# A change to a kernel

A Trainium2 kernel in raw Bass. Each change is traced through the code before it is run; then its result is given, and at the end why.

## The inputs

From the reference program:

~~~python
D_MODEL = 1024
BATCH = 1
SEQ = 256
DEPTH = 2
N_EVEN = (DEPTH + 1) // 2
N_ODD = DEPTH // 2
A_WIDTH = D_MODEL // 2
A_GROUP = 128
A_GROUPS = A_WIDTH // A_GROUP
A_CHUNK = 128
LN_EPS = 1e-5
B_WIDTH = D_MODEL // 2
B_HEAD = 64
B_HEADS = B_WIDTH // B_HEAD
LORA_W = 64
LORA_A = 64
LORA_G = 128
GN_EPS = 64e-5
SHIFT_W = 3 * B_WIDTH + LORA_W + LORA_A + LORA_G
EVEN_IN = 2 * A_WIDTH + SHIFT_W
C_HEAD = 64
C_HEADS = D_MODEL // C_HEAD
C_PATTERNS = ((128, 1), (512, 4), (2048, 16))
Q_BLOCK = 128
NEG_INF = -1e30
D_FF = 2816
CONV_WIDTH = 3
RMS_EPS = 1e-6
N_EVEN_2 = (DEPTH + 1) // 2
N_ODD_2 = DEPTH // 2
N_SUB = 3
FFN_RES = 0.5
D_FF_2 = ((8 * D_MODEL // 3 + 127) // 128) * 128
POOL_WINDOWS = (2, 4, 8, 16)
POOL_GROUPS = len(POOL_WINDOWS)
POOL_DIM = D_MODEL // 2
POOL_GROUP_DIM = POOL_DIM // POOL_GROUPS
D_SSM = D_MODEL
SSD_HEADDIM = 64
SSD_HEADS = D_SSM // SSD_HEADDIM
SSD_GROUPS = 2
D_STATE = 128
CONV_K = 4
CONV_DIM = D_SSM + 2 * SSD_GROUPS * D_STATE
def setup_inputs(seed=0):
    out = dict(first_inputs(seed))
    for name, value in second_inputs(seed + 1).items():
        if name != "x":
            out[name + "_2"] = value
    for name, value in third_inputs(seed + 2).items():
        if name != "x":
            out[name + "_3"] = value
    return out
def setup_inputs(seed=0):
    import zlib
    import numpy as np
    out = dict(_drawn_inputs(seed))
    spreads = {}
    factors = {'ev_ln_g': 5.213,
     'ev_ln_b': 4.75,
     'ev_b_s': 3.521,
     'ev_w2': 6.523,
     'ev_a0': 2.914,
     'ev_k_k': 8.0,
     'ev_k_a': 6.025,
     'ev_gn_g': 6.441,
     'ev_gn_b': 5.47,
     'od_norm': 8.0,
     'pool_scale_2': 5.388,
     'ssd_conv_b_2': 6.823,
     'ssd_d_2': 6.97,
     'ssd_norm_g_2': 3.486,
     'mla_q_norm_g_2': 8.0,
     'mla_kv_norm_g_2': 7.605,
     'gla_out_norm_3': 3.205,
     'conv_b_3': 4.033}
    for name, (base, spread) in spreads.items():
        noise = np.random.default_rng([zlib.crc32(name.encode()), seed]).standard_normal(out[name].shape)
        drawn = base * np.exp(spread * noise) if base else spread * noise
        out[name] = jnp.asarray(drawn.astype(out[name].dtype))
    for name, factor in factors.items():
        out[name] = (out[name] * factor).astype(out[name].dtype)
    return out
~~~

## The kernel

This version passes the check below. Parts that the changes do not touch are left out, as marked.

~~~python
from contextlib import ExitStack
import numpy as np
import concourse.bass as bass
from concourse import mybir
F32 = mybir.dt.float32
F32R = mybir.dt.float32r
I32 = mybir.dt.int32
ALU = mybir.AluOpType
ACT = mybir.ActivationFunctionType
P = 128
T = 256
NCH = T // P
D = 1024
KD = D // P
DFF = 2816
KF = DFF // P
TILES = 16
UNIT = TILES * P
SLOTS = 3
HALF_E = float(np.exp(-0.5))
STREAM = [
# ... lines 22 to 28 stand in the diff
BASE = {}
UNITS = 0
for _n, _k, _c in STREAM:
    BASE[_n] = UNITS
    UNITS += _c
VECS = [
# ... lines 35 to 57 left out
def shape_constants():
# ... lines 59 to 72 left out
    tt, kk = np.arange(T)[:, None], np.arange(T)[None, :]
# ... lines 74 to 78 left out
    rot = np.zeros((P, P))
# ... lines 80 to 99 left out
class Steps:
# ... lines 101 to 107 left out
    def at(self, name):
        return self.known[name] if self.known is not None else 1
def three_blocks(nc, dram, out, counts):
    S = Steps(counts)
    stack = ExitStack()
    with stack:
        def sb(name, shape, dt=F32):
            return stack.enter_context(nc.sbuf_tensor(name, shape, dt))
        def sem(name):
            return stack.enter_context(nc.semaphore(name))
        ring = sb("ring", [P, SLOTS, UNIT])
        w_hi = sb("w_hi", [P, SLOTS, UNIT], F32R)
        w_lo = sb("w_lo", [P, SLOTS, UNIT], F32R)
        x = sb("x", [P, KD, T])
        hf = sb("hf", [P, KD, T])
# ... lines 123 to 125 left out
        rstd = sb("rstd", [P, T])
# ... lines 127 to 133 left out
        with ExitStack() as over:
# ... lines 135 to 138 left out
            g_hi = over.enter_context(nc.sbuf_tensor("g_hi", [P, KF, T], F32R))
            g_lo = over.enter_context(nc.sbuf_tensor("g_lo", [P, KF, T], F32R))
        with ExitStack() as over:
            over.enter_context(nc.sbuf_tensor("below", [P, mixed_size - 8 * T], F32))
            e_hi = over.enter_context(nc.sbuf_tensor("e_hi", [P, 4, T], F32R))
            e_lo = over.enter_context(nc.sbuf_tensor("e_lo", [P, 4, T], F32R))
        with ExitStack() as over:
            p_hi = over.enter_context(nc.sbuf_tensor("p_hi", [P, KD, T], F32R))
            over.enter_context(nc.sbuf_tensor("below_a", [P, T], F32))
            a_hi = over.enter_context(nc.sbuf_tensor("a_hi", [P, 4, T], F32R))
            a_lo = over.enter_context(nc.sbuf_tensor("a_lo", [P, 4, T], F32R))
            over.enter_context(nc.sbuf_tensor("below_p", [P, 10752 - 17 * T], F32))
            p_lo = over.enter_context(nc.sbuf_tensor("p_lo", [P, KD, T], F32R))
        with ExitStack() as over:
            over.enter_context(nc.sbuf_tensor("below_o", [P, 9728], F32))
            o_hi = over.enter_context(nc.sbuf_tensor("o_hi", [P, KD, T], F32R))
            o_lo = over.enter_context(nc.sbuf_tensor("o_lo", [P, KD, T], F32R))
        mix = sb("mix", [P, mixed_size])
        h_hi = sb("h_hi", [P, KD, T], F32R)
        h_lo = sb("h_lo", [P, KD, T], F32R)
        ps = [stack.enter_context(nc.psum_tensor(f"ps{i}", [P, 512], F32)) for i in range(8)]
        w_full = [sem(f"w_full{i}") for i in range(SLOTS)]
        hi_ready, unit_done = sem("hi_ready"), sem("unit_done")
        lo_ready = [sem(f"lo_ready{i}") for i in range(SLOTS)]
        z_free = sem("z_free")
        taps_done, silu_done, g_done = sem("taps_done"), sem("silu_done"), sem("g_done")
# ... lines 165 to 171 left out
        def after(name):
            return steps[name.split(":")[0]], S.at(name)
        def step(name):
            S.mark(name)
            return steps[name.split(":")[0]], 1
        def load_sem(name):
            if name not in loaded:
                loaded[name] = sem("load_" + name)
            return loaded[name]
        def V(name, j=0, n=1):
            return vec[:, VCOL[name] + j:VCOL[name] + j + n]
# ... lines 183 to 201 left out
        zbase, n = {}, 0
# ... lines 203 to 206 left out
        def hi(act, n, i=0):
            if not isinstance(i, int) or n < UNITS:
                act.wait_ge(w_full[n % SLOTS], 16 * (n // SLOTS + 1) + i * 16)
                if n >= SLOTS:
                    act.wait_ge(unit_done, n - SLOTS + 1 + i * 3)
                act.activation(w_hi[:, n % SLOTS], ring[:, n % SLOTS], ACT.Copy).then_inc(hi_ready, 1)
        def lo(dve, n, i=0):
            if not isinstance(i, int) or n < UNITS:
                dve.wait_ge(hi_ready, n + 1 + i * 3)
                dve.tensor_tensor(w_lo[:, n % SLOTS], ring[:, n % SLOTS], w_hi[:, n % SLOTS],
                                  ALU.subtract).then_inc(lo_ready[n % SLOTS], 1)
        def lo_half(dve, n, half):
            cols = slice(half * UNIT // 2, (half + 1) * UNIT // 2)
            if half == 0:
                dve.wait_ge(hi_ready, n + 1)
            done = dve.tensor_tensor(w_lo[:, n % SLOTS, cols], ring[:, n % SLOTS, cols], w_hi[:, n % SLOTS, cols],
                                     ALU.subtract)
            if half == 1:
                done.then_inc(lo_ready[n % SLOTS], 1)
        def product(pe, o, w, a_hi, a_lo, first, last, **kw):
# ... lines 227 to 233 stand in the diff
                for k in range(ks):
                    pe.wait_ge(*after(f"act:{parts}.hi{k}"))
                    for b in range(2):
                        c, o = (2 * k + b) * P, ps[bank][:, b * T:(b + 1) * T]
                        pe.matmul(o, w_hi[:, s, c:c + P], h_hi[:, k], start=b == 0 and k == 0, stop=False,
                                  skip_group_check=True)
                        pe.matmul(o, w_lo[:, s, c:c + P], h_hi[:, k], start=False, stop=False, skip_group_check=True)
                for k in range(ks):
                    if k % 2 == 0:
                        pe.wait_ge(*after(f"dve:{parts}.lo{k // 2}"))
                    for b in range(2):
                        c, o = (2 * k + b) * P, ps[bank][:, b * T:(b + 1) * T]
# ... lines 246 to 251 stand in the diff
                                   h_hi[:, k], h_lo[:, k], k == 0, k == ks - 1)
            done.then_inc(unit_done, 1)
        def a_unit_by_token(pe, n, bank):
            pe.wait_ge(lo_ready[n % SLOTS], n // SLOTS + 1)
            s = n % SLOTS
            for c in range(NCH):
                o = ps[bank][:, c * T:(c + 1) * T]
                for k in range(KD):
                    t = slice(c * P, (c + 1) * P)
                    wh, wl = w_hi[:, s, k * T:(k + 1) * T], w_lo[:, s, k * T:(k + 1) * T]
# ... lines 262 to 264 left out
            done.then_inc(unit_done, 1)
        def down_block(b, far, banks=(2, 3, 4, 5)):
            return ps[6][:, 0:T] if far and b == 7 else ps[banks[b // 2]][:, (b % 2) * T:(b % 2 + 1) * T]
        def b_unit(pe, n, i, a_hi, a_lo, first, last, tag=None, far=False, banks=(2, 3, 4, 5)):
            pe.wait_ge(lo_ready[n % SLOTS], n // SLOTS + 1 + i)
            s = n % SLOTS
            tiles = [(kk, b) for kk in range(2) for b in range(8)]
            if tag:
                tiles = [(kk, b) for q in range(3) for kk in range(2) for b in (2 * q, 2 * q + 1)]
                tiles += [(0, 6), (1, 6), (0, 7), (1, 7)]
            for kk, b in tiles:
                c = (8 * kk + b) * P
                done = product(pe, down_block(b, far, banks), (w_hi[:, s, c:c + P], w_lo[:, s, c:c + P]), a_hi(kk), a_lo(kk),
                               first and kk == 0 and (b % 2 == 0 or far and b == 7), last and kk == 1 and b % 2 == 1,
                               skip_group_check=True)
                if tag and kk == 1 and b in ((1, 3, 5, 6) if far else (1, 3, 5)):
                    done.then_inc(*step(f"pe:{tag}.b{b // 2}"))
            done.then_inc(unit_done, 1)
        def norm_act(act, tag, src, kb, size, eps, ready, shift=None, dst=0, split=True, between=None):
# ... lines 284 to 291 left out
        def norm_act_squares(act, tag, src, kb, eps, ready, dst=0):
            for q, (k, n) in enumerate(square_tiles(tag, kb)):
                for w in ready(q):
                    act.wait_ge(*w)
                act.activation(hf[:, dst + k:dst + k + n], src[:, k:k + n], ACT.Square).then_inc(*step(f"act:{tag}.sq{q}"))
                if q == 0:
                    act.activation(root[:, 2:3], eps_at[eps], ACT.Sqrt)
        def norm_act_root(act, tag, size, eps):
            act.wait_ge(*after(f"pe:{tag}.ss"))
            act.activation(root[:, 0:2], ps[norm_banks(tag)[0]][:, 0:2], ACT.Sqrt, scale=1.0 / size,
                           bias=eps_at[eps]).then_inc(*step(f"act:{tag}.rms"))
        def norm_act_parts(act, tag, kb, shift=None, dst=0):
            for k in range(kb):
                act.wait_ge(*after(f"dve:{tag}.h{k}"))
                src, dest = hf[:, dst + k], h_hi[:, dst + k]
                done = act.activation(dest, src, ACT.Copy) if shift is None else \
# ... lines 308 to 314 stand in the diff
                pool.tensor_tensor(hf[:, 2 * q], hf[:, 2 * q], hf[:, 2 * q + 1],
                                   ALU.add).then_inc(*step(f"pool:{tag}.pair{q}"))
        def keep_warm(pe, n, bank=1):
            for _ in range(n):
                pe.matmul(ps[bank][:, 0:T], ones, tri, start=True, stop=True)
        def norm_pe(pe, tag, kb, dst=0):
            if tag not in STAGES:
# ... lines 322 to 328 stand in the diff
                    done = pe.matmul(sums[:, c:c + 1], hf[:, k, c * P:(c + 1) * P], ones[:, 0:1],
                                     start=k == 0 and c == 0, stop=k == 4 and c == 1, skip_group_check=True)
                if k == 0:
                    keep_warm(pe, 1, warm)
            done.then_inc(*step(f"pe:{tag}.ss"))
            keep_warm(pe, 1, warm)
            norm_pe_over(pe, tag)
            keep_warm(pe, 2, warm)
        def norm_pe_sums(pe, tag, kb, dst=0):
            sums = norm_banks(tag)[0]
            for k in range(kb):
                if k % 2 == 0:
                    pe.wait_ge(*after(f"act:{tag}.sq{k // 2}"))
                for c in range(NCH):
                    done = pe.matmul(ps[sums][:, c:c + 1], hf[:, dst + k, c * P:(c + 1) * P], ones[:, 0:1],
                                     start=k == 0 and c == 0, stop=k == kb - 1 and c == 1, skip_group_check=True)
            done.then_inc(*step(f"pe:{tag}.ss"))
        def norm_pe_over(pe, tag):
            over = norm_banks(tag)[1]
            pe.wait_ge(*after(f"dve:{tag}.rstd"))
            for c in range(NCH):
                done = pe.matmul(ps[over][:, c * P:(c + 1) * P], rtok[:, c:c + 1].broadcast_to([P, P]), ident,
                                 start=True, stop=True)
            done.then_inc(*step(f"pe:{tag}.over"))
        def norm_dve(dve, tag, src, kb, gain, shift=None, dst=0, split=True, to=None):
            norm_dve_root(dve, tag)
            norm_dve_parts(dve, tag, src, kb, gain, shift, dst, split, to)
        def norm_dve_root(dve, tag):
            dve.wait_ge(*after(f"act:{tag}.rms"))
            dve.reciprocal(rtok[:], root[:, 0:2]).then_inc(*step(f"dve:{tag}.rstd"))
        def norm_dve_parts(dve, tag, src, kb, gain, shift=None, dst=0, split=True, to=None):
            dve.wait_ge(*after(f"pe:{tag}.over"))
            rstd_over = ps[norm_banks(tag)[1]][:, 0:T]
            for k in range(kb):
                dve.scalar_tensor_tensor(out=hf[:, dst + k] if to is None else to[:, k], in0=src[:, k],
                                         scalar=gain(k), in1=rstd_over, op0=ALU.mult,
                                         op1=ALU.mult).then_inc(*step(f"dve:{tag}.h{k}"))
            for q in range(kb // 2 if split else 0):
                dve.wait_ge(*after(f"act:{tag}.hi{2 * q + 1}"))
                k = dst + 2 * q
                if shift is None:
                    done = dve.tensor_tensor(h_lo[:, k:k + 2], hf[:, k:k + 2], h_hi[:, k:k + 2], ALU.subtract)
                else:
                    for j in range(2):
# ... lines 373 to 379 stand in the diff
                    lo_half(dve, between, 0)
                far = tag.startswith("ffn")
                dve.wait_ge(*(after(f"pe:{tag}.b{q}") if q < 3 + far else (unit_done, last_unit + 1)))
                banks = DOWN_BANKS.get(tag, (2, 3, 4, 5))
                for b in range(k, k + n):
                    o = down_block(b, far, banks)
                    if factor is None and n == 1:
                        done = dve.tensor_tensor(x[:, b], o, x[:, b], ALU.add)
                    elif factor is not None:
# ... lines 389 to 396 left out
        def b_stage_pe(pe, name, waits, tag, shift=0):
            for l in range(count[name]):
                if waits[l]:
                    pe.wait_ge(*after(waits[l]))
                far = 2 * l >= KD
                end = l == count[name] - 1
                b_unit(pe, BASE[name] + l, 0, lambda kk: e_hi[:, 2 * l + kk - KD] if far else h_hi[:, (2 * l + kk + shift) % KD],
                       lambda kk: e_lo[:, 2 * l + kk - KD] if far else h_lo[:, (2 * l + kk + shift) % KD],
                       l == 0, end, tag if end else None)
# ... lines 406 to 408 left out
        def b_stage_act(act, name, owed=0):
            for l in range(count[name] - owed):
                hi(act, BASE[name] + l + SLOTS)
        def b_stage_dve(dve, name, owed=0):
            for l in range(count[name] - owed):
                lo(dve, BASE[name] + l + SLOTS)
# ... lines 415 to 427 left out
        def a_stage_pe(pe, name, parts, ch, by_token=0, half_last=False, ks=KD, before={}):
            b = BASE[name]
            def one(n, i):
                if zbase[name] >= 3 or n - b >= 3:
                    pe.wait_ge(z_free, zbase[name] + n - b - 2 + i * 3)
                a_unit(pe, n, (n - b) % 3, i, ks=ks, parts=parts if n == b else None)
            groups(pe, name, 0, ch - half_last, one)
            if half_last:
                pe.wait_ge(z_free, zbase[name] + ch - 3)
                a_unit(pe, b + ch - 1, (ch - 1) % 3, 0, blocks=1, ks=ks)
            for l in range(ch, ch + by_token):
                if l in before:
                    before[l]()
                pe.wait_ge(z_free, zbase[name] + l - 2)
                a_unit_by_token(pe, b + l, l % 3)
        def a_stage_act(act, name, off, ch, tok=None, by_token=0, half_last=False, behind={}):
            b = BASE[name]
            def one(n, i):
                act.wait_ge(unit_done, n + 1 + i * 3)
                act.activation(mix[:, bass.ds(off + (n - b) * 512 + i * 1536, 512)], ps[(n - b) % 3][:],
                               ACT.Copy).then_inc(z_free, 1)
                hi(act, n + SLOTS, i)
            groups(act, name, 0, ch - half_last, one)
            if half_last:
                n = b + ch - 1
                act.wait_ge(unit_done, n + 1)
                act.activation(mix[:, off + (ch - 1) * 512:off + (ch - 1) * 512 + T], ps[(n - b) % 3][:, 0:T],
                               ACT.Copy).then_inc(z_free, 1)
                hi(act, n + SLOTS)
            for l in range(ch, ch + by_token):
                act.wait_ge(unit_done, b + l + 1)
                act.activation(tok(l - ch), ps[l % 3][:].rearrange("p (c n) -> p c n", c=2),
                               ACT.Copy).then_inc(z_free, 1)
# ... lines 461 to 463 left out
        def a_stage_dve(dve, name, ch=None, behind={}):
            groups(dve, name, 0, ch or count[name], lambda n, i: lo(dve, n + SLOTS, i))
            for l in range(ch or count[name], count[name]):
                lo(dve, BASE[name] + l + SLOTS)
                if l in behind:
                    behind[l]()
            dve.wait_ge(z_free, zbase[name] + count[name])
        MODS = {"ffn0": 0, "ffn1": 1, "ffn2": 2, "ffn3": 3}
        FFN_TURNS = 9
# ... lines 473 to 664 left out
        def bank(i, *shape):
            names = "abcde"[:len(shape)]
            return ps[i][:, 0:int(np.prod(shape))].rearrange(
                f"p ({' '.join(names)}) -> p {' '.join(names)}", **dict(zip(names[1:], shape[1:])))
# ... lines 669 to 1200 left out
        def att_pe(pe, a):
            for w in a["pe_waits"]:
                pe.wait_ge(*after(w))
            for k in range(a["heads"] // 2 + 3):
                att_pe_step(pe, a, k)
# ... lines 1206 to 1242 left out
        def att_act(act, a):
            for k in range(1, a["heads"] // 2 + 4):
                att_act_step(act, a, k)
# ... lines 1246 to 1269 left out
        def att_dve(dve, a):
            for k in range(a["heads"] // 2 + 3):
                att_dve_step(dve, a, k)
        def att_dve_step(dve, a, k, between=None):
# ... lines 1274 to 1301 left out
            if m >= 0 and m % 2 == 1:
                j = m // 2
                dve.wait_ge(*after(f"act:{t}.hi{j}"))
                dve.tensor_tensor(a["to"][1][:, 2 * j:2 * j + 2], bank(6 + j % 2, 2, T), a["to"][0][:, 2 * j:2 * j + 2],
                                  ALU.subtract).then_inc(*step(f"dve:{t}.lo{j}"))
        def att_rows(a, h, c):
            return a["s"][:, h % 6, 0:P] if c == 0 else a["s"][:, h % 6, P:3 * P]
        def att_parts(a):
            return [f"dve:{a['tag']}.lo{j}" for j in range(a["heads"] // 4)]
        def att_places(off):
            return {"s": carve(off, 6, 3 * P), "pt": carve(off + 18 * P, 2, 3 * P), "st": carve(off + 24 * P, 4, 16, NCH)}
# ... lines 1313 to 1316 left out
        dil = {
# ... lines 1318 to 1328 left out
        def dil_pe(pe):
            b = BASE["qkv"]
            def att(l):
                k = DIL_STEP[l]
                if k < 8:
                    pe.wait_ge(*dil_copied("k", k // 2))
                if k >= 3:
                    pe.wait_ge(*dil_copied("v", (k - 3) // 2))
                att_pe_step(pe, dil, k)
            for l, (what, _) in enumerate(DIL_ORDER):
                if l in DIL_STEP:
                    att(l)
                if l >= 2:
                    pe.wait_ge(z_free, zbase["qkv"] + l - 1)
# ... lines 1343 to 1346 left out
            pe.wait_ge(z_free, zbase["qkv"] + 12)
            for l in range(4):
                att(12 + l)
                pe.wait_ge(*after(f"dve:dil.att.lo{l}"))
                if l == 0:
                    pe.wait_ge(*after("dve:dil.att.max7"))
                b_unit(pe, BASE["od_out"] + l, 0, lambda kk: o_hi[:, 2 * l + kk], lambda kk: o_lo[:, 2 * l + kk], l == 0, l == 3,
                       "dil" if l == 3 else None, banks=DOWN_BANKS["dil"])
        def dil_act(act):
            b = BASE["qkv"]
            act.dma_start(dl_bias, dram["c_dil"]).then_inc(load_sem("dil"), 16)
            for l, (what, j) in enumerate(DIL_ORDER):
                if l in DIL_STEP:
                    att_act_step(act, dil, DIL_STEP[l])
                act.wait_ge(unit_done, b + l + 1)
                if what == "v":
                    done = act.activation(dl_v[:, :, 256 * j:256 * j + 256], ps[l % 2][:].rearrange("p (c n) -> p c n", c=2), ACT.Copy)
                else:
                    to = dl_q if what == "q" else dl_k
                    done = act.activation(to[:, 2 * j:2 * j + 2], ps[l % 2][:].rearrange("p (c n) -> p c n", c=2), ACT.Copy)
                done.then_inc(z_free, 1)
# ... lines 1368 to 1372 left out
        def dil_dve(dve):
            b = BASE["qkv"]
            for l in range(16):
                low = (lambda l=l: lo(dve, b + l + 2)) if 1 <= l <= 14 else None
                if l == 3:
                    dve.wait_ge(load_sem("dil"), 16)
# ... lines 1379 to 1383 left out
        ml_in = carve(0, 10, T)
        ml_q = carve(2560, 12, T)
        ml_k = carve(5632, 8, T)
        ml_v = carve(7680, NCH, D)
        ml_c = carve(9728, 3 * P + P + 1)
        ml_bias, ml_rot, ml_invf = ml_c[:, 0:384], ml_c[:, 384:512], ml_c[:, 512:513]
        ml_pos, ml_ang, ml_turn, ml_sin, ml_cos = (carve(10496 + T * j, T) for j in range(5))
        ml_t = carve(12032, 5, T)
        TWO_PI = [6.28125, 0.0019350051879882812, 2 * np.pi - 6.28125 - 0.0019350051879882812]
        MAGIC = 1.5 * 2.0 ** 23
        mla = {
            "tag": "mla.att", "heads": 16, "scale": float(1 / np.sqrt(96)),
            "terms": lambda h: [(head_rows(ml_q, h), head_rows(ml_k, h)),
                                (ml_q[32 * (h % 4):32 * (h % 4) + 32, 8 + h // 4],
# ... lines 1398 to 1484 stand in the diff
            dve.tensor_scalar(ml_ang, ml_turn, ml_invf, None, ALU.mult).then_inc(*step("dve:mla.a0"))
            dve.wait_ge(*after("dve:mla.a0"))
            dve.tensor_scalar(ml_turn, ml_ang, float(1 / (2 * np.pi)), MAGIC, ALU.mult, ALU.add).then_inc(*step("dve:mla.t0"))
            dve.wait_ge(*after("dve:mla.t0"))
            dve.tensor_scalar(ml_turn, ml_turn, MAGIC, None, ALU.subtract).then_inc(*step("dve:mla.t1"))
            for j in range(3):
                dve.wait_ge(*after("dve:mla.t1" if j == 0 else f"dve:mla.a{j}"))
                dve.scalar_tensor_tensor(out=ml_ang, in0=ml_turn, scalar=-float(TWO_PI[j]), in1=ml_ang, op0=ALU.mult,
# ... lines 1493 to 1504 stand in the diff
                done = dve.tensor_tensor(ml_t[:, 2 * j:2 * j + n], bank(2 + j, 2, T)[:, 0:n], by_block(ml_sin, n), ALU.mult)
            done.then_inc(*step("dve:mla.partner"))
            dve.wait_ge(*after("dve:mla.c1"))
            dve.tensor_tensor(ml_q[:, 8:12], ml_q[:, 8:12], by_block(ml_cos, 4), ALU.mult)
            dve.tensor_tensor(ml_in[:, 8], ml_in[:, 8], ml_cos, ALU.mult).then_inc(*step("dve:mla.xc"))
            dve.wait_ge(*after("dve:mla.xc"))
# ... lines 1511 to 1520 stand in the diff
        sd_cb = carve(6400, 12, T)
        sd_const = carve(9472, 3072)
        sd_count = sd_const[:, 0:1024].rearrange("p (g t) -> p g t", g=4)
        sd_sel = sd_const[:, 1024:3072].rearrange("p (h n) -> p h n", h=16)
        sd_pw = carve(12544, 4, P)
# ... lines 1526 to 1541 left out
        def ssd_pool(pool):
            pool.wait_ge(load_sem("ssd"), 32)
            pool.wait_ge(z_free, zbase["ab_in"] + 9)
# ... lines 1545 to 1552 left out
            for g in range(4):
                src = sd_pb if g % 2 else sd_pa
# ... lines 1555 to 1557 left out
            pool.tensor_tensor(sd_pd, sd_pd, sd_u, ALU.subtract).then_inc(*step("pool:ssd.d"))
            for j in range(3):
                s = slice(2 * j, 2 * j + 2)
                pool.wait_ge(*after(f"dve:ssd.yz{j}"))
                pool.tensor_tensor(hf[:, s], sd_y[:, s], sd_y[:, s], ALU.mult).then_inc(*step(f"pool:ssd.gsq{j}"))
                if j == 1:
                    pool.wait_ge(*after("pool:ssd.gsq1"))
                    pool.tensor_tensor(hf[:, 0:2], hf[:, 0:2], hf[:, 2:4], ALU.add).then_inc(*step("pool:ssd.gs0"))
                if j == 2:
                    pool.wait_ge(*after("pool:ssd.gsq2"))
                    pool.tensor_tensor(hf[:, 4], hf[:, 4], hf[:, 5], ALU.add).then_inc(*step("pool:ssd.gs1"))
        SD_Y_BANK = (6, 7, 6, 7)
        def ssd_pe(pe):
            for l in range(count["ab_in"]):
# ... lines 1572 to 1608 left out
                pe.wait_ge(z_free, zbase["ab_in"] + l - 2)
# ... lines 1610 to 1615 left out
            def warm(n):
# ... lines 1617 to 1964 left out
            def squares():
                for h in range(4):
                    pe.wait_ge(*after(f"pool:gla.gpair{h}"))
                    for c in range(NCH):
                        done = pe.matmul(ps[6][:, 4 * c + h:4 * c + h + 1], hf[:, 2 * h, c * P:(c + 1) * P],
                                         ones[:, 0:1], start=True, stop=True)
                done.then_inc(*step("pe:gla.gss"))
# ... lines 1972 to 2043 left out
            def squares():
                act.activation(root[:, 2:3], eps_at[1e-6], ACT.Sqrt)
                for h in range(4):
                    act.wait_ge(*after(f"pe:gla.o{h}"))
                    act.activation(hf[:, 2 * h:2 * h + 2], bank(2 + h, 2, T), ACT.Square).then_inc(*step(f"act:gla.gsq{h}"))
# ... lines 2049 to 2162 left out
        with nc.Block() as block:
            @block.sync
            def _(sp):
# ... lines 2166 to 2207 left out
                if last.startswith("fin"):
                    sp.wait_ge(*after(f"dve:{last}.h7"))
                    src = hf if last == "fin3" else x
                else:
                    sp.wait_ge(*after(f"dve:{last}.res4"))
                    src = x
# ... lines 2214 to 2225 left out
            def _(act):
                act.wait_ge(const_in, 16)
                owed = None
                for i, s in enumerate(STAGES):
# ... lines 2230 to 2233 left out
                    owed = None if s.startswith("fin") else last_unit[s] + SLOTS
# ... lines 2235 to 2241 left out
            def _(dve):
# ... lines 2243 to 2246 left out
                owed = None
                lo(dve, 0)
                for i, s in enumerate(STAGES):
                    norm_dve(dve, s, x, KD, norm_of[s][0], shift=norm_of[s][1], split=not s.startswith("fin"),
                             to=x if s.startswith("fin") and s != "fin3" else None)
                    for n in ([1, 2] if i == 0 else [owed] if owed else []):
                        lo(dve, n)
                    owed = None if s.startswith("fin") else last_unit[s] + SLOTS
# ... lines 2255 to 2261 left out
            def _(pool):
                pool.wait_ge(const_in, 16)
                owed = None
                for s in STAGES:
                    norm_pool(pool, s)
                    if owed and not s.startswith("fin"):
                        ffn_pool_owed(pool, owed)
                        owed = None
                    if s.startswith("ffn"):
                        owed = last_unit[s] + 2
# ... lines 2272 to 2278 left out
def a_units(w):
    k, n = w.shape
    full = np.zeros((D, n), w.dtype)
    full[:k] = w
    return full.reshape(KD, P, n // 256, 256).transpose(2, 1, 0, 3).reshape(n // 256, P, UNIT)
def b_units(w):
    return w.reshape(-1, 2, P, D).transpose(0, 2, 1, 3).reshape(-1, P, UNIT)
def pad_columns(w, n):
    full = np.zeros((w.shape[0], n), w.dtype)
    full[:, :w.shape[1]] = w
    return full
# ... lines 2290 to 2296 left out
def lay_out(a):
    at = {}
# ... lines 2299 to 2311 left out
    at["ffn1"] = lambda: ffn_units(a["ff_w_up"][1], a["ff_w_down"][1])
    for i in range(4):
        at[f"ffn{2 + i}"] = lambda i=i: ffn_units(a["ffn_w13_2"][i // 2, i % 2], a["ffn_w2_2"][i // 2, i % 2])
    def ab_in():
        w = a["ab_w_in_2"][0]
        u, z, xs, bc, dt = (w[:, c:d] for c, d in ((0, 512), (512, 1536), (1536, 2560), (2560, 3072), (3072, 3088)))
        return a_units(pad_columns(np.concatenate([bc, xs, pad_columns(dt, 128), u, z], 1), 26 * 128))
    at["ab_in"] = ab_in
    at["ab_out"] = lambda: b_units(a["ab_w_out_2"][0])
# ... lines 2321 to 2333 stand in the diff
        qa, ka, va, ra, lr, qb, kb, vb, gates = (w[:, c[j]:c[j + 1]] for j in range(9))
# ... lines 2335 to 2341 stand in the diff
    at["mix_out"] = lambda: b_units(a["w_out_3"][0])
    at["ffn6"] = lambda: ffn_units(a["w_up_3"][0], a["w_down_3"][0])
    weights = np.empty((UNITS, P, UNIT), np.float32)
    for name, _, n in STREAM:
        got = at[name]()
# ... lines 2347 to 2404 left out
~~~

## The check

Each version is built for the chip and then run in the instruction-level simulator with its race detector on. The run must end, and the outputs must be finite and agree with the reference within bounds. A version can fail by a data race, a semaphore race, a deadlock, NaN or inf, wrong values, a read of memory that it has not written, or a refusal by the build. The simulator fills memory that was never written with NaN and refuses most reads of bytes that still belong to an earlier tile.

## Change 1, to the kernel above

~~~diff
--- before.py
+++ after.py
@@ -22,7 +22,7 @@
     ("ev_in", "A", 11), ("ev_out", "B", 4), ("ffn0", "F", 33),
     ("qkv", "A", 12), ("od_out", "B", 4), ("ffn1", "F", 33),
     ("ffn2", "F", 33), ("ab_in", "A", 13), ("ab_out", "B", 6), ("ffn3", "F", 33),
-    ("ffn4", "F", 33), ("mla_in", "A", 5), ("uq", "A", 6), ("ukv", "B", 2), ("mla_o", "B", 4), ("ffn5", "F", 33),
+    ("ffn4", "F", 33), ("mla_in", "A", 13), ("mla_o", "B", 4), ("ffn5", "F", 33),
     ("gla_in", "A", 27), ("br_gla", "B", 4), ("br_moba", "B", 2), ("mix_out", "B", 4), ("ffn6", "F", 33),
 ]
 STAGES = ['ev', 'ffn0', 'dil', 'ffn1', 'fin1', 'ffn2', 'ssd', 'ffn3', 'ffn4', 'mla', 'ffn5', 'fin2', 'gla', 'ffn6', 'fin3']
@@ -227,7 +227,7 @@
             pe.matmul(o, w[0], a_hi, start=first, stop=False, **kw)
             pe.matmul(o, w[0], a_lo, start=False, stop=False, **kw)
             return pe.matmul(o, w[1], a_hi, start=False, stop=last, **kw)
-        def a_unit(pe, n, bank, i=0, blocks=2, ks=KD, parts=None):
+        def a_unit(pe, n, bank, i=0, blocks=2, ks=KD, parts=None, mid=None):
             pe.wait_ge(lo_ready[n % SLOTS], n // SLOTS + 1 + i)
             s = n % SLOTS
             if parts:
@@ -246,6 +246,8 @@
                         done = pe.matmul(o, w_hi[:, s, c:c + P], h_lo[:, k], start=False, stop=b == 1 and k == ks - 1,
                                          skip_group_check=True)
             for b in range(0 if parts else blocks):
+                if b == 1 and mid:
+                    mid()
                 for k in range(ks):
                     c = (2 * k + b) * P
                     done = product(pe, ps[bank][:, b * T:(b + 1) * T], (w_hi[:, s, c:c + P], w_lo[:, s, c:c + P]),
@@ -308,7 +310,7 @@
                     act.activation(dest, src, ACT.Identity, bias=shift(k))
                 done.then_inc(*step(f"act:{tag}.hi{k}"))
         def norm_banks(tag):
-            return (3, 5) if tag == "mla.kv" else (4, 7) if tag == "ffn1" else (0, 7) if tag in STAGES else (6, 7)
+            return (2, 3) if tag in ("mla.kv", "mla.q") else (4, 7) if tag in ("ffn1", "ffn5") else (0, 7) if tag in STAGES else (6, 7)
         def norm_pool(pool, tag):
             for q in range(3):
                 pool.wait_ge(*after(f"act:{tag}.sq{q}"))
@@ -322,7 +324,7 @@
                 norm_pe_sums(pe, tag, kb, dst)
                 norm_pe_over(pe, tag)
                 return
-            sums, warm = ps[norm_banks(tag)[0]], 6 if tag == "ffn1" else 1
+            sums, warm = ps[norm_banks(tag)[0]], 6 if tag in ("ffn1", "ffn5") else 1
             for k, w in ((0, "pool:{}.pair0"), (2, "pool:{}.pair1"), (6, "act:{}.sq3"), (7, "act:{}.sq4"), (4, "pool:{}.pair2")):
                 pe.wait_ge(*after(w.format(tag)))
                 for c in range(NCH):
@@ -373,7 +375,7 @@
                         done = dve.scalar_tensor_tensor(out=h_lo[:, k + j], in0=hf[:, k + j], scalar=shift(k + j),
                                                         in1=h_hi[:, k + j], op0=ALU.add, op1=ALU.subtract)
                 done.then_inc(*step(f"dve:{tag}.lo{q}"))
-        DOWN_BANKS = {"dil": (2, 3, 0, 1)}
+        DOWN_BANKS = {"dil": (2, 3, 0, 1), "mla": (2, 3, 0, 1)}
         def residual_dve(dve, tag, last_unit, factor=None, between=None):
             for q, (k, n) in enumerate(square_tiles(tag, KD)):
                 if q == 1 and between is not None:
@@ -1398,87 +1400,145 @@
                                  ml_in[32 * (h % 4):32 * (h % 4) + 32, 8])],
             "v": lambda h, s: ml_v[:, s, 64 * h:64 * h + 64],
             "bias": lambda h, c: ml_bias[:, 0:P] if c == 0 else ml_bias[:, P:3 * P],
-            "pe_waits": ["dve:mla.rope", "act:mla.k", "act:mla.v"], "deep": 1, "to": (h_hi, h_lo), **att_places(13312),
+            "deep": 0, "to": (o_hi, o_lo), **att_places(13824),
         }
+        ML_KV, ML_V, ML_ROPE, ML_K, ML_R, ML_N = 0, 4, 5, 6, 7, 9
+        ML_BANK = {0: 0, 1: 1, 2: 0, 3: 1, 5: 0, 7: 2, 8: 0, 9: 1, 10: 0, 11: 1, 12: 0}
+        ML_FREE = {2: 1, 3: 2, 5: 3, 8: 6, 9: 7, 10: 9, 11: 10, 12: 11}
+        ML_HEAD = {11: 1, 12: 3, 13: 5, 14: 8, 15: 9, 16: 10}
+        ML_MID = {10: 0, 11: 2, 12: 4}
+        ml_kv_in, ml_q_in = ml_in[:, 0:2], ml_in[:, 2:8]
         def mla_pe(pe):
-            for l in range(5):
-                if l >= 3:
-                    pe.wait_ge(z_free, zbase["mla_in"] + l - 2)
-                if l == 4:
-                    norm_pe(pe, "mla.q", 6)
-                a_unit(pe, BASE["mla_in"] + l, l % 3, 0, blocks=2 if l < 4 else 1, parts="mla" if l == 0 else None)
-            norm_pe_sums(pe, "mla.kv", 2, dst=6)
-            a_stage_pe(pe, "uq", "mla.q", 6, ks=6)
-            norm_pe_over(pe, "mla.kv")
-            pe.wait_ge(z_free, zbase["uq"] + 6)
-            pe.wait_ge(load_sem("mla"), 32)
-            for j in range(5):
-                src = ml_in[:, 8] if j == 4 else ml_q[:, 8 + j]
-                done = pe.matmul(bank(2 + j // 2, 2, T)[:, j % 2], ml_rot, src, start=True, stop=True)
-            done.then_inc(*step("pe:mla.rot"))
-            for w in ("act:mla.kv.hi1", "dve:mla.kv.lo0"):
-                pe.wait_ge(*after(w))
-            n = BASE["ukv"]
-            pe.wait_ge(lo_ready[n % SLOTS], n // SLOTS + 1)
-            for c in range(NCH):
-                for half in range(2):
-                    o = ps[6 * c + half][:]
-                    for kk in range(2):
-                        t = slice(c * P, (c + 1) * P)
-                        e = kk * D + half * 512
-                        wh, wl = w_hi[:, n % SLOTS, e:e + 512], w_lo[:, n % SLOTS, e:e + 512]
-                        pe.matmul(o, h_hi[:, 6 + kk, t], wh, start=kk == 0, stop=False)
-                        pe.matmul(o, h_lo[:, 6 + kk, t], wh, start=False, stop=False)
-                        done = pe.matmul(o, h_hi[:, 6 + kk, t], wl, start=False, stop=kk == 1)
-            done.then_inc(unit_done, 1)
-            pe.wait_ge(*after("dve:mla.partner"))
-            b_unit(pe, n + 1, 0, lambda kk: h_hi[:, 6 + kk], lambda kk: h_lo[:, 6 + kk], True, True)
-            att_pe(pe, mla)
-            b_stage_pe(pe, "mla_o", att_parts(mla), "mla")
+            b, z = BASE["mla_in"], zbase["mla_in"]
+            def att(k):
+                if k == 0:
+                    pe.wait_ge(*after("dve:mla.rope"))
+                if k < 8:
+                    pe.wait_ge(z_free, z + ML_N + k // 2 + 1)
+                att_pe_step(pe, mla, k)
+            def turned():
+                pe.wait_ge(z_free, z + ML_R + 2)
+                pe.wait_ge(load_sem("mla"), 32)
+                for j in range(5):
+                    src = ml_in[:, 8] if j == 4 else ml_q[:, 8 + j]
+                    done = pe.matmul(bank(2 + j // 2, 2, T)[:, j % 2], ml_rot, src, start=True, stop=True)
+                done.then_inc(*step("pe:mla.rot"))
+            def values():
+                n = b + ML_V
+                for w in ("act:mla.kv.hi1", "dve:mla.kv.lo0"):
+                    pe.wait_ge(*after(w))
+                pe.wait_ge(lo_ready[n % SLOTS], n // SLOTS + 1)
+                for c in range(NCH):
+                    for half in range(2):
+                        o = ps[4 + 2 * c + half][:]
+                        for kk in range(2):
+                            t = slice(c * P, (c + 1) * P)
+                            e = kk * D + half * 512
+                            wh, wl = w_hi[:, n % SLOTS, e:e + 512], w_lo[:, n % SLOTS, e:e + 512]
+                            pe.matmul(o, e_hi[:, kk, t], wh, start=kk == 0, stop=False)
+                            pe.matmul(o, e_lo[:, kk, t], wh, start=False, stop=False)
+                            done = pe.matmul(o, e_hi[:, kk, t], wl, start=False, stop=kk == 1)
+                done.then_inc(unit_done, 1)
+            for l in range(13):
+                if l == 2:
+                    norm_pe_sums(pe, "mla.kv", 2, dst=6)
+                if l == 3:
+                    norm_pe_over(pe, "mla.kv")
+                if l == ML_V:
+                    values()
+                    norm_pe_sums(pe, "mla.q", 6)
+                    continue
+                if l == ML_K:
+                    norm_pe_over(pe, "mla.q")
+                    pe.wait_ge(z_free, z + 4)
+                    pe.wait_ge(*after("act:mla.v2"))
+                    b_unit(pe, b + l, 0, lambda kk: e_hi[:, kk], lambda kk: e_lo[:, kk], True, True, banks=(1, 4, 5, 6))
+                    continue
+                if l in ML_HEAD:
+                    att(ML_HEAD[l])
+                if l in ML_FREE:
+                    pe.wait_ge(z_free, z + ML_FREE[l])
+                a_unit(pe, b + l, ML_BANK[l], blocks=1 if l == ML_ROPE else 2, ks=6 if l >= ML_R else KD,
+                       parts="mla" if l == 0 else "mla.q" if l == ML_R else None,
+                       mid=turned if l == ML_N else (lambda: att(ML_MID[l])) if l in ML_MID else None)
+            for l in range(4):
+                att(ML_HEAD[13 + l])
+                if l == 0:
+                    att(6), att(7)
+                    pe.wait_ge(*after("dve:mla.att.max7"))
+                pe.wait_ge(*after(f"dve:mla.att.lo{l}"))
+                b_unit(pe, BASE["mla_o"] + l, 0, lambda kk: o_hi[:, 2 * l + kk], lambda kk: o_lo[:, 2 * l + kk], l == 0, l == 3,
+                       "mla" if l == 3 else None, banks=DOWN_BANKS["mla"])
         def mla_act(act):
+            b, z = BASE["mla_in"], zbase["mla_in"]
             act.dma_start(ml_c, dram["c_mla"]).then_inc(load_sem("mla"), 16)
             act.dma_start(ml_pos.bitcast(I32), dram["pos"].partition_broadcast(P)).then_inc(load_sem("mla"), 16)
-            def copy(l):
-                w = 2 * T if l < 4 else T
-                act.wait_ge(unit_done, BASE["mla_in"] + l + 1)
-                act.activation(mix[:, 512 * l:512 * l + w], ps[l % 3][:, 0:w], ACT.Copy).then_inc(z_free, 1)
-                hi(act, BASE["mla_in"] + l + SLOTS)
-            copy(0), copy(1), copy(2)
-            norm_act_squares(act, "mla.q", ml_in, 6, 1e-6, lambda q: [(z_free, zbase["mla_in"] + q + 1)])
-            copy(3)
-            norm_act_root(act, "mla.q", 768, 1e-6)
-            norm_act_squares(act, "mla.kv", ml_in[:, 6:8], 2, 1e-6, lambda q: [(z_free, zbase["mla_in"] + 4)], dst=6)
-            copy(4)
-            norm_act_parts(act, "mla.q", 6)
-            act.wait_ge(*after("dve:mla.q.rstd"))
-            norm_act_root(act, "mla.kv", 256, 1e-6)
-            a_stage_act(act, "uq", 2560, 6)
-            norm_act_parts(act, "mla.kv", 2, dst=6)
-            act.wait_ge(*after("dve:mla.ang"))
-            act.activation(ml_sin, ml_ang, ACT.Sin)
-            act.activation(ml_cos, ml_ang, ACT.Sin, scale=0.5).then_inc(*step("act:mla.sin"))
-            act.wait_ge(unit_done, BASE["ukv"] + 1)
-            for c in range(NCH):
-                for half in range(2):
-                    done = act.activation(ml_v[:, c, 512 * half:512 * half + 512], ps[6 * c + half][:], ACT.Copy)
-            done.then_inc(*step("act:mla.v"))
-            act.wait_ge(unit_done, BASE["ukv"] + 2)
-            for j in range(4):
-                done = act.activation(ml_k[:, 2 * j:2 * j + 2], bank(2 + j, 2, T), ACT.Copy)
-            done.then_inc(*step("act:mla.k"))
-            for j in range(2):
-                hi(act, BASE["ukv"] + j + SLOTS)
-            att_act(act, mla)
-            b_stage_act(act, "mla_o", owed=1)
+            def squares(tag, j, dst):
+                act.wait_ge(z_free, z + (1 if tag == "mla.kv" else 2 + j))
+                src = ml_kv_in if tag == "mla.kv" else ml_q_in[:, 2 * j:2 * j + 2]
+                act.activation(hf[:, dst:dst + 2], src, ACT.Square).then_inc(*step(f"act:{tag}.sq{j}"))
+            def halves():
+                for k in range(2):
+                    act.wait_ge(*after(f"dve:mla.kv.h{k}"))
+                    act.activation(e_hi[:, k], hf[:, 6 + k], ACT.Copy).then_inc(*step(f"act:mla.kv.hi{k}"))
+            for l in range(13):
+                if l == 2:
+                    norm_act_root(act, "mla.kv", 256, 1e-6)
+                if l == 3:
+                    halves()
+                if l == ML_K:
+                    norm_act_parts(act, "mla.q", 6)
+                    act.wait_ge(*after("dve:mla.ang"))
+                    act.activation(ml_sin, ml_ang, ACT.Sin)
+                    act.activation(ml_cos, ml_ang, ACT.Sin, scale=0.5).then_inc(*step("act:mla.sin"))
+                if l in ML_HEAD:
+                    att_act_step(act, mla, ML_HEAD[l])
+                if l in ML_MID and ML_MID[l]:
+                    att_act_step(act, mla, ML_MID[l])
+                act.wait_ge(unit_done, b + l + 1)
+                if l == ML_V:
+                    for c in range(NCH):
+                        for half in range(2):
+                            j = 2 * c + half
+                            done = act.activation(ml_v[:, c, 512 * half:512 * half + 512], ps[4 + j][:], ACT.Copy)
+                            done.then_inc(*((z_free, 1) if j == 3 else step(f"act:mla.v{j}")))
+                    norm_act_root(act, "mla.q", 768, 1e-6)
+                elif l == ML_K:
+                    for j, o in enumerate((1, 4, 5, 6)):
+                        done = act.activation(ml_k[:, 2 * j:2 * j + 2], bank(o, 2, T), ACT.Copy)
+                    done.then_inc(z_free, 1)
+                elif l == ML_ROPE:
+                    act.activation(ml_in[:, 8], ps[ML_BANK[l]][:, 0:T], ACT.Copy).then_inc(z_free, 1)
+                else:
+                    j = 2 * l if l < 4 else 8 + 2 * (l - ML_R) if l < ML_N else 2 * (l - ML_N)
+                    to = ml_in if l < 4 else ml_q
+                    act.activation(to[:, j:j + 2], bank(ML_BANK[l], 2, T), ACT.Copy).then_inc(z_free, 1)
+                if l == 3:
+                    squares("mla.q", 2, 4)
+                hi(act, b + l + SLOTS)
+                if l == 0:
+                    squares("mla.kv", 0, 6)
+                if l in (1, 2):
+                    squares("mla.q", l - 1, 2 * l - 2)
+            for l in range(4):
+                att_act_step(act, mla, ML_HEAD[13 + l])
+                if l == 0:
+                    att_act_step(act, mla, 6), att_act_step(act, mla, 7)
+                if l < 3:
+                    hi(act, BASE["mla_o"] + l + SLOTS)
         def mla_dve(dve):
-            for l in range(3):
-                lo(dve, BASE["mla_in"] + l + SLOTS)
-            norm_dve_root(dve, "mla.q")
-            lo(dve, BASE["mla_in"] + 3 + SLOTS)
-            norm_dve_parts(dve, "mla.q", ml_in, 6, lambda k: V("mla_q_norm_g_2", k))
-            lo(dve, BASE["mla_in"] + 4 + SLOTS)
-            dve.wait_ge(*after("pe:mla.q.over"))
+            b = BASE["mla_in"]
+            lo(dve, b + 3)
+            lo(dve, b + 4)
             norm_dve_root(dve, "mla.kv")
+            lo(dve, b + 5)
+            dve.wait_ge(*after("pe:mla.kv.over"))
+            for k in range(2):
+                dve.scalar_tensor_tensor(out=hf[:, 6 + k], in0=ml_kv_in[:, k], scalar=V("mla_kv_norm_g_2", k), in1=ps[3][:, 0:T],
+                                         op0=ALU.mult, op1=ALU.mult).then_inc(*step(f"dve:mla.kv.h{k}"))
+            dve.wait_ge(*after("act:mla.kv.hi1"))
+            dve.tensor_tensor(e_lo[:, 0:2], hf[:, 6:8], e_hi[:, 0:2], ALU.subtract).then_inc(*step("dve:mla.kv.lo0"))
+            lo(dve, b + 6)
             dve.wait_ge(load_sem("mla"), 32)
             dve.tensor_copy(ml_turn, ml_pos.bitcast(I32)).then_inc(*step("dve:mla.pos"))
             dve.wait_ge(*after("dve:mla.pos"))
@@ -1493,12 +1553,16 @@
                                          op1=ALU.add).then_inc(*step(f"dve:mla.a{j + 1}"))
             dve.wait_ge(*after("dve:mla.a3"))
             dve.tensor_scalar(ml_ang, ml_ang, 3.1415925, -3.1415925, ALU.min, ALU.max).then_inc(*step("dve:mla.ang"))
-            a_stage_dve(dve, "uq")
-            norm_dve_parts(dve, "mla.kv", ml_in[:, 6:8], 2, lambda k: V("mla_kv_norm_g_2", k), dst=6)
+            norm_dve_root(dve, "mla.q")
+            lo(dve, b + 7)
+            norm_dve_parts(dve, "mla.q", ml_q_in, 6, lambda k: V("mla_q_norm_g_2", k))
+            lo(dve, b + 8)
             dve.wait_ge(*after("act:mla.sin"))
             dve.tensor_tensor(ml_cos, ml_cos, ml_cos, ALU.mult).then_inc(*step("dve:mla.c0"))
             dve.wait_ge(*after("dve:mla.c0"))
             dve.tensor_scalar(ml_cos, ml_cos, -2.0, 1.0, ALU.mult, ALU.add).then_inc(*step("dve:mla.c1"))
+            for l in (9, 10, 11):
+                lo(dve, b + l)
             dve.wait_ge(*after("pe:mla.rot"))
             for j in range(3):
                 n = 2 if j < 2 else 1
@@ -1511,10 +1575,14 @@
             dve.wait_ge(*after("dve:mla.partner"))
             dve.tensor_tensor(ml_q[:, 8:12], ml_q[:, 8:12], ml_t[:, 0:4], ALU.add)
             dve.tensor_tensor(ml_in[:, 8], ml_in[:, 8], ml_t[:, 4], ALU.add).then_inc(*step("dve:mla.rope"))
-            att_dve(dve, mla)
-            for j in range(2):
-                lo(dve, BASE["ukv"] + j + SLOTS)
-            b_stage_dve(dve, "mla_o", owed=2)
+            for l in range(10, 17):
+                low = (lambda l=l: lo(dve, b + l + 2)) if l <= 15 else None
+                if l in ML_HEAD:
+                    att_dve_step(dve, mla, ML_HEAD[l], low)
+                if l in ML_MID:
+                    att_dve_step(dve, mla, ML_MID[l], None if l in ML_HEAD else low)
+                if l == 13:
+                    att_dve_step(dve, mla, 6), att_dve_step(dve, mla, 7)
         mixers["pe"]["mla"], mixers["act"]["mla"], mixers["dve"]["mla"] = mla_pe, mla_act, mla_dve
         sd_raw, sd_dt = carve(0, 12, T), carve(3072, T)
         sd_u, sd_z = carve(3328, 4, T), carve(4352, 8, T)
@@ -2321,13 +2389,12 @@
     def mla_in():
         w = a["mla_w_in_2"][0]
         rope = w[:, 1024:1056]
-        return a_units(pad_columns(np.concatenate([w[:, :1024]] + [rope] * 4, 1), 5 * 256))
-    def uq():
-        w = a["mla_w_uq_2"][0].reshape(768, 16, 96)
-        return a_units(np.concatenate([w[:, :, :64].reshape(768, -1), w[:, :, 64:].reshape(768, -1)], 1))
-    def ukv():
-        w = a["mla_w_ukv_2"][0].reshape(256, 16, 128)
-        return np.concatenate([b_units(w[:, :, 64:].reshape(256, -1)), b_units(w[:, :, :64].reshape(256, -1))])
+        u = a_units(pad_columns(np.concatenate([w[:, 768:1024], w[:, :768]] + [rope] * 4, 1), 5 * 256))
+        q = a["mla_w_uq_2"][0].reshape(768, 16, 96)
+        q = a_units(np.concatenate([q[:, :, 64:].reshape(768, -1), q[:, :, :64].reshape(768, -1)], 1))
+        kv = a["mla_w_ukv_2"][0].reshape(256, 16, 128)
+        v, k = b_units(kv[:, :, 64:].reshape(256, -1)), b_units(kv[:, :, :64].reshape(256, -1))
+        return np.concatenate([u[:4], v, u[4:], k, q])
     def gla_in():
         w = a["w_in_3"][0]
         c = np.cumsum([0, 512, 512, 1024, 1024, 16, 512, 512, 512, 2048])
@@ -2335,7 +2402,7 @@
         u = a_units(pad_columns(np.concatenate([qa, ka, pad_columns(lr, 128), ra, qb, kb, gates], 1), 42 * 128))
         v = a_units(np.concatenate([va, vb], 1))
         return np.concatenate([u[:5], v[:4], u[5:9], v[4:], u[9:]])
-    at["mla_in"], at["uq"], at["ukv"], at["gla_in"] = mla_in, uq, ukv, gla_in
+    at["mla_in"], at["gla_in"] = mla_in, gla_in
     at["mla_o"] = lambda: b_units(a["mla_w_o_2"][0])
     at["br_gla"] = lambda: b_units(a["w_branch_gla_3"][0])
     at["br_moba"] = lambda: b_units(a["w_branch_moba_3"][0])
~~~

### Trace

1. Hunks in order.
   - STREAM: `mla_in` becomes 13 units; `uq` and `ukv` go.
   - `a_unit` gains `mid`, called before block 1.
   - `norm_banks`: `mla.kv` and `mla.q` use (2,3), `ffn5` uses (4,7). The warm bank is 6 for `ffn5`.
   - `DOWN_BANKS`: `mla` uses (2,3,0,1).
   - The `mla` dict drops `pe_waits`, sets `deep` to 0, sends results to `(o_hi, o_lo)`, and moves its places to 13824.
   - `mla_pe`, `mla_act` and `mla_dve` are rewritten, with attention steps between units.
   - Host layout: units are kv, three q, v, rope, k, six uq.

2. Is the unit order consistent? `np.concatenate([u[:4], v, u[4:], k, q])` gives u0..u3 at 0..3, v at 4, rope at 5, k at 6 and q at 7..12. These match `ML_V=4, ML_ROPE=5, ML_K=6, ML_R=7, ML_N=9`. The rotary columns (512) come first in q, so units 7 and 8 fill `ml_q[:,8:12]` by `8 + 2*(l-ML_R)`. Units 9..12 fill `ml_q[:,0:8]`. Unit 0 fills `ml_in[:,0:2]`, which is `ml_kv_in`. The total is 4+1+1+1+6 = 13.

3. z_free: each unit gives one increment. V gives it only at j == 3, and K once after its four copies. After unit l the count is z+l+1. Unit 2 (bank 0) waits z+1, unit 3 (bank 1) z+2, and unit 5 (bank 0) z+3. K waits z+4 for bank 1 and `act:mla.v2` for banks 4, 5 and 6. Unit 8 (bank 0) waits z+6, unit 9 (bank 1) z+7, 10 z+9, 11 z+10 and 12 z+11. Each covers the previous copy from that bank.

4. Unit 7 uses bank 2 with no `ML_FREE` entry. Was bank 2 read by the norm root? `norm_pe_over(pe,"mla.q")` at l == 6 waits `dve:mla.q.rstd`, which follows `act:mla.q.rms`, the reader of bank 2. The line closes this. For V, bank 7 held the `mla` rstd; unit 0's `parts` waits on `dve:mla.lo` follow all its DVE readers.

5. `hf` reuse: `squares("mla.kv",0,6)` follows unit 0's copy, so unit 0's matmuls have finished and the PE has waited on all `dve:mla.lo`. The earlier `hf` readers are done. The kv write to `hf[:,6+k]` waits `pe:mla.kv.over`, after the sums have read it.

6. kv halves go to `e_hi`/`e_lo`, written by ACT and DVE. The PE waits `act:mla.kv.hi1` and `dve:mla.kv.lo0` before V. K reads them later on the same queue with the same facts established.

7. Rotation: `turned` runs in unit 9's middle. It waits z+9, so units 7 and 8 are copied, and `load_sem("mla")` at 32. It writes banks 2, 3 and 4: bank 2 was copied by unit 7, bank 3 was read for `mla.q.h` before `mla.q.lo` let unit 7 run, and bank 4 was copied before z+7. `dve:mla.rope` is waited on at `att(0)`.

8. Weight supply: `mla_act` issues `hi` for b+3..b+15 and then `mla_o`+3..+5, which are b+16..b+18. DVE issues `lo` for 3, 4, 5, 6, 7, 8, then 9, 10, 11, then l+2 for l = 10..15, which is 12..17. The unit b+17 is the first of `mla_o`'s four plus the following stage: 13 + 4 = 17. One ACT unit is beyond DVE, at b+18; the removed code also left more owed to DVE (`owed=2`) than to ACT (`owed=1`). The shared tail is left out, so nothing is claimed from it.

9. New destination of attention: `"to": (o_hi, o_lo)`. Which bytes are these? `below_o` is 9728 words and `o_hi` is KD*T = 2048 words above it, in an `ExitStack` closed before `mix = sb("mix", ...)`. The base is therefore that of `mix`, as `below` with `mixed_size - 8 * T` also shows. So `o_hi` is mix 9728..11776 and `o_lo` is 11776..13824. The new `att_places(13824)` starts exactly after them: `s` 13824..16128, `pt` to 16896, `st` to 17024.

10. What else lives at 9728? `ml_c = carve(9728, 3 * P + P + 1)` stands unchanged: the hunk offset before line 1398 is only the two lines added in `a_unit`. The old `a_stage_act(act, "uq", 2560, 6)` beside `ml_q = carve(2560, 12, T)` shows that carve offsets are mix offsets. So `ml_c` is 9728..10241, and `ml_bias` (`ml_c[:, 0:384]`) is 9728..10112. `o_hi[:,0:2]` is 9728..10240 and covers all of `ml_bias` and `ml_rot`. The old destination `h_hi` did not lie in mix.

11. Is the bias still live when `o_hi[:,0:2]` is written? `"bias"` serves every head h, so pairs 0..7 need it, and the PE handles scores in steps k < 8. The lo write `a["to"][1][:, 2*j:2*j+2]` occurs at odd m with j = m//2. Eleven DVE steps (0..10) must reach m = 7, so lo0 falls no later than step 4. That lo0 waits `act:mla.att.hi0`, which is the write to `a["to"][0][:, 0:2]`. Steps 5, 6 and 7 (l = 13, then the two extra calls) come after it, so those pairs take a mask overwritten by attention output. Rotation and angles are past by then; only `ml_bias` is still in use.

12. Is the overwrite at least ordered against the bias reads? The body of `att_dve_step` is left out except its end, where the lo branch sits last. If DVE reads the bias, the read for pair 4 in step 4 is issued before that wait. ACT's hi0 needs the PE result of pair 1, and no printed line makes ACT's step 4 wait for DVE's work on pair 4. With `s` holding six heads (three pairs), pairs 2 to 4 are in flight while pair 1's output is copied. So the hi0 write and the pair-4 bias read are apparently unordered, a read/write conflict on 9728..10112. The exact hidden waits could order them, in which case the later reads are of bytes overwritten by attention output.

13. Remaining places. `mla` down banks 2, 3, 0, 1: the PE waits `dve:mla.att.max7` before the first `b_unit`. `ffn5` norm banks (4,7) with warm bank 6 stay clear of banks 0..3, which the `mla` residual reads.

14. Weighing: supply, banks and z_free counts close. The change places the attention result on top of the live mask in `ml_c`, so a pass would need the mask to be dead by step 4, and it is not. The first symptom is forecast as a data race between ACT's `o_hi[:,0:2]` write and the bias read of a pair in flight. If hidden waits order that pair, a refused read of the overwritten mask (wrong values on a chip) from heads 10 onward is the alternative.

Verdict before the run: it fails with a data race (chance of passing: 5 in 100).

### Result

The version failed with a data race.

~~~text
RaceCondition: Single-core race (core 0)
WRITE(o_hi) without proper synchronization with prior op READ(mix) which is DVE instruction #1523, but this WRITE is only synchronized with DVE instructions through #1518.
Prior Instruction I-16435 : DVE TENSOR_TENSOR_REDUCE_ADD_MAX out=[dt.float32@mix_set+14976:[[21504, 128], [1, 128]], dt.float32@mix_set+16914:[[21504, 128], [1, 1]]] in=[dt.float32@ps3_set:[[512, 128], [1, 128]], dt.float32@mix_set+9728:[[21504, 128], [1, 128]], -300000000000000000000000000000000000000, 1] isa_opcode=174 verify=True op_name=TENSOR_TENSOR_REDUCE_ADD_MAX rd1_en=True subdim=0 shape=CustomDveShape.TTSS imm2=0.0 row=2 perf_max=0 stateful=False 
Current Instruction I-13758 : ACT Activation wait:S[pe_steps]>=207 out=[dt.float32r@o_hi_set:[[2048, 128], [1, 512]]] in=[dt.float32@ps6_set:[[512, 128], [1, 512]], 0, 1, 0] func=ActivationFunctionType.Copy  update:S[act_steps]++1
~~~

## Trying a fix

Step 12 found this, on step 10's overlap. The READ at `mix_set+9728` is the 128-column `ml_bias` of `c == 0`; outputs 14976 and 16914 make it head 9, pair 4. The ACT write to `o_hi_set`, 512 columns, is hi0. Mask and attention output need separate bytes.

~~~diff
--- before.py
+++ after.py
@@ -1388,5 +1388,5 @@
         ml_k = carve(5632, 8, T)
         ml_v = carve(7680, NCH, D)
-        ml_c = carve(9728, 3 * P + P + 1)
+        ml_c = carve(17024, 3 * P + P + 1)
         ml_bias, ml_rot, ml_invf = ml_c[:, 0:384], ml_c[:, 384:512], ml_c[:, 512:513]
         ml_pos, ml_ang, ml_turn, ml_sin, ml_cos = (carve(10496 + T * j, T) for j in range(5))
~~~

The table moves to 17024..17537, above `st`, which ends at 17024, and below `e_hi`, which starts at 21504 - 2048 = 19456. Bias, rotation and frequencies are slices of it and follow. The position and angle tiles still lie under `o_hi`, but are dead after `dve:mla.rope`. Risks are an earlier stage's access to the new bytes when the table is loaded, and a hidden fault in the late attention steps 5 to 10. Chance of passing: 85 in 100.

The patched version passed the check.

The pass confirms that moving `ml_c` to 17024..17537 cures the fault: mask and attention output share no word, with no wait added. It gives up 513 free words of `mix` and no part of the change. Moving the destination's 4096 words to 17024..21120 instead was not tried. They would lie partly over `e_hi` and `e_lo`, which start at 19456 and whose last printed reader in this stage is the K unit, and the `dil` stage, which uses `o_hi` and `o_lo` too, would move with them. Reading 16914 as head 9 assumes a layout of `st` that left-out lines use. The patched version was not run on a chip.

## Why change 1 failed

The rule that decides the case is on the Trainium skill's page "Trainium Architecture — The Big Picture": engines run in parallel, and unsynced access to the same memory is a real hazard. Before the change the result went to `h_hi`, `h_lo`, outside `mix`. A chip would be harmed: even if the copy came just after that read, later heads would take attention output as their mask (not run).

The trace in hindsight. The forecast of the failure was right. Steps 9 to 12 decided it and hold.

Step 14's "heads 10 onward" holds on its own condition: if the pair-4 read were ordered before the write, heads 8 and 9 would keep the mask. In the run that read was not ordered, so pair 4 is exposed as well.

Step 12's "apparently unordered" rested on left-out lines of `att_dve_step` and `att_act_step`; the message settles it. Step 8's open point about b+18 is settled by the pass of the patched version, which leaves the supply unchanged. Step 8 describes b+17 badly: the four units of `mla_o` are b+13 to b+16, and b+17 is the first unit of `ffn5`. Its counts are not affected. Step 11's placing of lo0 by step 4 was inferred, and the message does not give the step.

To carry over. When a change redirects a result into a buffer laid over a shared region, add up its word range and compare it with every carve whose contents are still needed, or that is written, between the first write of the result and its last read, constants such as masks included.
